# A change to a kernel

A Trainium2 kernel in raw Bass. Each change is traced through the code before it is run; then its result is given, and at the end why.

## The inputs

From the reference program:

~~~python
D_MODEL = 2048
BATCH = 1
SEQ = 1024
DEPTH = 1
MIX_WIDTH = D_MODEL
HEAD_DIM = 64
BLOCK = 128
ROPE_THETA = 10000.0
EPS = 1e-6
NEG_INF = -1e30
A_WIDTH = MIX_WIDTH // 2
A_VDIM = 2 * HEAD_DIM
A_HEADS = A_WIDTH // A_VDIM
A_SUB = HEAD_DIM
B_WIDTH = MIX_WIDTH - A_WIDTH
B_HEADS = B_WIDTH // HEAD_DIM
B_KV_HEADS = B_HEADS // 8
B_GROUP = B_HEADS // B_KV_HEADS
WINDOW = 128
SPLIT_SIZES = (
    A_HEADS * 2 * A_SUB,
    A_HEADS * 2 * A_SUB,
    A_WIDTH,
    A_WIDTH,
    B_HEADS * HEAD_DIM,
    B_KV_HEADS * HEAD_DIM,
    B_KV_HEADS * HEAD_DIM,
    B_WIDTH,
)
PROJ_WIDTH = sum(SPLIT_SIZES)
SPLIT_IDX = tuple(int(i) for i in np.cumsum(SPLIT_SIZES)[:-1])
kernel_name = "hymba_diffattn_swa_sinks_layer"
_drawn_inputs = setup_inputs
def setup_inputs(seed: int = 0) -> dict:
    key = jax.random.key(seed)
    ks = jax.random.split(key, 16)
    f32 = jnp.float32
    x = jax.random.normal(ks[0], (BATCH, SEQ, D_MODEL), f32)
    positions = jnp.broadcast_to(jnp.arange(SEQ, dtype=jnp.int32), (BATCH, SEQ))
    gain = lambda k, shape: 1.0 + 0.05 * jax.random.normal(k, shape, f32)
    return {
        "x": x,
        "positions": positions,
        "norm_w": gain(ks[1], (DEPTH, D_MODEL)),
        "w_in": jax.random.normal(ks[2], (DEPTH, D_MODEL, PROJ_WIDTH), f32) * D_MODEL ** -0.5,
        "q_norm_a": gain(ks[3], (DEPTH, A_SUB)),
        "k_norm_a": gain(ks[4], (DEPTH, A_SUB)),
        "lambda_q1": 0.1 * jax.random.normal(ks[5], (DEPTH, A_SUB), f32),
        "lambda_k1": 0.1 * jax.random.normal(ks[6], (DEPTH, A_SUB), f32),
        "lambda_q2": 0.1 * jax.random.normal(ks[7], (DEPTH, A_SUB), f32),
        "lambda_k2": 0.1 * jax.random.normal(ks[8], (DEPTH, A_SUB), f32),
        "subln_w": gain(ks[9], (DEPTH, A_VDIM)),
        "q_norm_b": gain(ks[10], (DEPTH, HEAD_DIM)),
        "k_norm_b": gain(ks[11], (DEPTH, HEAD_DIM)),
        "sinks": 0.5 * jax.random.normal(ks[12], (DEPTH, B_HEADS), f32),
        "w_out": jax.random.normal(ks[13], (DEPTH, MIX_WIDTH, D_MODEL), f32) * MIX_WIDTH ** -0.5,
    }
def setup_inputs(seed=0):
    import zlib
    import numpy as np
    out = dict(_drawn_inputs(seed))
    spreads = {}
    factors = {'q_norm_a': 2.742,
     'k_norm_a': 3.454,
     'lambda_q1': 200.0,
     'lambda_q2': 2.994,
     'lambda_k2': 4.603,
     'subln_w': 3.179,
     'q_norm_b': 8.0,
     'k_norm_b': 8.0,
     'sinks': 200.0}
    for name, (base, spread) in spreads.items():
        noise = np.random.default_rng([zlib.crc32(name.encode()), seed]).standard_normal(out[name].shape)
        drawn = base * np.exp(spread * noise) if base else spread * noise
        out[name] = __import__('jax').numpy.asarray(drawn.astype(out[name].dtype))
    for name, factor in factors.items():
        out[name] = (out[name] * factor).astype(out[name].dtype)
    return out
~~~

## The kernel

This version passes the check below. Parts that the changes do not touch are left out, as marked.

~~~python
import math
from contextlib import ExitStack
import concourse.bass as bass
import numpy as np
from concourse import mybir
F32 = mybir.dt.float32
F32R = mybir.dt.float32r
I32 = mybir.dt.int32
ALU = mybir.AluOpType
ACT = mybir.ActivationFunctionType
AX = mybir.AxisListType.X
P = 128
D = 2048
S = 1024
HD = 64
HALF = HD // 2
NR = S // P
KT = D // P
AH = 8
BC = 4
AW = 1024
QB0 = 4 * AW
KB0 = QB0 + 1024
VB0 = KB0 + 128
# ... lines 25 to 29 left out
NQ_IN = 4 * (2 + 4 * (AH + BC))
N_AT_A = [1, 1, 1, 1, 2, 2, 2, 2]
KINDS = "A" * AH + "B" * BC
PHASES = [(0, 1), (1, 6), (7, 1), (8, 1), (9, 1), (10, 1), (11, 1), (12, 1)]
SP_PHASES = [(0, 1), (1, 5), (6, 1), (7, 1), (8, 1), (9, 1), (10, 1), (11, 1), (12, 1)]
HALF_K = KT // 2
LEFTS = ["S3", "A12", "S2", "S1", "S4", "A22"]
LEFT_AT = {"S3": (0, 512), "A12": (HALF_K, 0), "S2": (HALF_K, 512), "S1": (0, 0), "S4": (HALF_K, 0), "A22": (0, 512)}
T_OF = {"S3": 1, "S2": 2, "S1": 0, "A22": 3}
# ... lines 39 to 48 left out
    kk, rest = divmod(j - first, every)
    return kk if rest == 0 and 0 <= kk < HALF_K else None
def kind(it):
    return KINDS[it] if 0 <= it < len(KINDS) else None
def proj_kind(it):
    return "O" if it == len(KINDS) else kind(it)
def tile_desc(c, p):
    k, c = c
    if k == "O":
        return dict(kind=k, p=p, T=26 + 2 * BC + p, GT=0, norm=False, turned=True)
    if k == "A":
        return dict(unit=c, p=p, kind=k, T=c * 3 + (2 + min(p, 3)), K=c * 2 + (1 + p), GT=c, w=p,
# ... lines 61 to 68 stand in the diff
    i = i % NR
    unit = it - 1 if back else it
    return dict(i=i, k=k, G=unit * NR + i, unit=unit) if k else None
def uses_of(first_it):
    out = []
    cur, prev, nxt = kind(first_it), kind(first_it - 1), kind(first_it + 1)
    proj = proj_kind(first_it + 1)
    for s in range(16):
        i = s // 2
        turned = []
        if s % 4 < 2 and s >= 4:
# ... lines 80 to 86 stand in the diff
            k, j = (cur, i - 1) if i >= 1 else (prev, NR - 1)
            if k:
                out += [("AT", j, m) for m in range(2 if k == "B" else N_AT_A[j])]
        else:
            k, j = (cur, i - 2) if i >= 2 else (prev, NR - 2 + i)
            if k == "A":
                out.append(("YT", j))
            out += turned
# ... lines 95 to 104 stand in the diff
    return n
_count_bases()
def use_number(name, it, first_it):
    return BASE[first_it] + uses_of(first_it).index(name) + (it - first_it) * len(uses_of(first_it))
def bank_of(name, first_it):
    return (BASE[first_it] + uses_of(first_it).index(name)) % 2
# ... lines 111 to 127 left out
def decoder_layer(nc, x, positions, norm_w, w_in, q_norm_a, k_norm_a, lambda_q1, lambda_k1,
# ... lines 129 to 132 left out
    x2, out2 = x[0], out[0]
    scr_a = nc.dram_tensor("qkv_a_dram", (AH, S, 3 * P), F32).ap()
    scr_q = nc.dram_tensor("q_b_dram", (BC, S, 2 * P), F32).ap()
    scr_kv = nc.dram_tensor("kv_b_dram", (S, 2 * P), F32).ap()
    scr_g = nc.dram_tensor("gates_dram", (AH + 2 * BC, P, S), F32).ap()
    scr_part = nc.dram_tensor("first_product_dram", (512, 1024), F32).ap()
    scr_t = nc.dram_tensor("w_out_sums_dram", (4, 1024, 1024), F32).ap()
    scr_y = nc.dram_tensor("y_dram", (D, S), F32).ap()
    with ExitStack() as ctx:
        def sb(name, shape, dt=F32):
            return ctx.enter_context(nc.sbuf_tensor(name, shape, dt))
        def sem(name):
            return ctx.enter_context(nc.semaphore(name))
        hT_hi = sb("hT_hi", [P, KT, S], F32R)
        hT_lo = sb("hT_lo", [P, KT, S], F32R)
        w_raw = sb("w_raw_sb", [P, 2, 512])
        w_hi = sb("w_hi_sb", [P, 4, 512], F32R)
        w_lo = sb("w_lo_sb", [P, 4, 512], F32R)
        with nc.sbuf_tensor("x_raw_sb", [P, 4 * D], F32) as x_raw_sb:
            x_raw = [x_raw_sb[:, j * D:(j + 1) * D] for j in range(3)]
            norm_rows = x_raw_sb[:, 3 * D:4 * D]
        parts = sb("attention_parts", [P, 8, S], F32R)
        k_dup = [parts[:, 0, :], parts[:, 1, :]]
        v_hi, v_lo = (parts[:, c, :].rearrange("p (n e) -> p n e", n=NR) for c in (2, 3))
        aT_hi, aT_lo = parts[:, 4, :], parts[:, 5, :]
# ... lines 158 to 167 stand in the diff
        ident = sb("ident", [P, P])
        cos_t = sb("cos_t", [P, NR, HALF])
        sin_t = sb("sin_t", [P, NR, HALF])
        head_w = sb("head_w", [P, 4, HD])
# ... lines 172 to 175 left out
        ss_x = sb("ss_x", [P, 2 * NR])
# ... lines 177 to 184 left out
        ss_h = sb("ss_h", [P, 24])
        stage = stage_rows[:, 0:1024].rearrange("p (b c) -> p b c", b=2)
# ... lines 187 to 193 stand in the diff
        p_proj = [ps_a[:, 0, :], ps_a[:, 1, :]]
        p_s = ps_a[:, 2:4, :]
        p_tr = [ps_b[:, 0, :], ps_b[:, 1, :]]
# ... lines 197 to 204 stand in the diff
            comb_chain comb_done at_hi pv_done o_read o_second o_joined o_squared o_pow o_ready b_sum probs_scaled
            out_ready row_summed pp_done
            t_in t_done t_stored a11_hi a11_lo s3_part s3_raw s3_hi s3_lo a12_hi a12_lo s2_part s2_raw s2_hi s2_lo
            s1_part s1_raw s1_hi s1_lo s4_part s4_raw s4_hi s4_lo a22_in a22_hi a22_lo p7_copied u_ready z_ready
            res_added""".split()
# ... lines 210 to 216 stand in the diff
        gate_ld, ystored = pair("gate_ld"), pair("ystored")
        res_in, out_st, p1_in = pair("res_in"), pair("out_st"), pair("p1_in")
        y_in = [sem(f"s_y_in{j}") for j in range(len(Y_PARTS))]
        block = ctx.enter_context(nc.Block())
        def wait(eng, s, value):
            if isinstance(value, int) and value <= 0:
                return
            eng.wait_ge(s, value)
# ... lines 225 to 232 left out
        def proj_tile(it, first, s):
# ... lines 234 to 239 left out
            if p:
                before = tile_desc((nxt, it + 1), p - 1)
            elif first == -1:
                before = KV_TILES[1]
            else:
                before = tile_desc((kind(first), it), 3)
# ... lines 246 to 253 left out
        def norm_block_back(it, first, s, back):
            tb = turned_before(it, first, s - back) if s >= back else None
            return tb if tb and tb[0]["norm"] and tb[2] == 1 else None
        def turned_before(it, first, s):
            d, u, before = proj_tile(it, first, s)
            if s % 4 > 1 or not before["turned"] or d is None and s > 1:
                return None
            name = ("PT", "before", s) if s < 2 else ("PT", s // 4 - 1, s % 2)
            return before, name, s % 2
# ... lines 263 to 270 stand in the diff
                sp.dma_start(w_raw[:, q % 2, :].rearrange("p (k c) -> p k c", k=4), src)\
                  .then_inc(w_in_sem[q % 2], 16)
            def load_quarter_o(p, q):
                Q = NQ_IN + 4 * p + q
                wait(sp, sm["w_lo_ready"], Q - 1)
                src = w_out[0, q * 2 * P:(q + 1) * 2 * P, p * 256:(p + 1) * 256].rearrange("(k r) c -> r k c", k=2)
                sp.dma_start(w_raw[:, Q % 2, :].rearrange("p (k c) -> p k c", k=2), src)\
                  .then_inc(w_in_sem[Q % 2], 16)
            def load_w_out(j):
# ... lines 280 to 284 left out
                if x in T_OF:
                    src = scr_t[T_OF[x], r, n * 512:(n + 1) * 512]
                else:
                    c = 1024 * OUT_OF[x][1] + n * 512
                    src = w_out[0, 1024 + kk * P:1024 + (kk + 1) * P, c:c + 512]
                if j == 0:
                    sp.wait_ge(sm["t_stored"], 64 * 2 * AH)
                wait(sp, sm["w_lo_ready"], Q - 1)
                sp.dma_start(w_raw[:, Q % 2, :], src).then_inc(w_in_sem[Q % 2], 16)
            def load_y(j):
# ... lines 295 to 297 left out
                sp.wait_ge(sm["w_used"], NQ_IN - 4 + (hi - 1) // 4 + 1)
                src = scr_y[lo * P:hi * P, :].rearrange("(k p) t -> p k t", p=P)
                sp.dma_start(hT_lo[:, lo:hi, :].bitcast(F32), src)\
                  .then_inc(y_in[j], 16)
            def load_a22():
# ... lines 303 to 305 left out
                sp.dma_start(hT_lo[:, 0:HALF_K, 512:1024].bitcast(F32), src).then_inc(sm["a22_in"], 16)
# ... lines 307 to 322 left out
            def load_ahead(it, first, s):
# ... lines 324 to 329 left out
                elif k:
                    c = it + (1 + far)
                    load_quarter(c * 4 + (2 + p), q, column(k, c, p))
                elif first == len(KINDS) - 1:
                    load_w_out(q)
                elif s < 4:
# ... lines 336 to 343 stand in the diff
                c = slice(p * P, (p + 1) * P)
                if d["kind"] == "A":
                    dst = scr_a[bass.ds(d["unit"], 1), t, c].rearrange("a (r t) c -> t (a r) c", r=4)
                elif d["kind"] == "B":
                    dst = scr_q[bass.ds(d["unit"] - AH, 1), t, c].rearrange("a (r t) c -> t (a r) c", r=4)
                elif d["kind"] == "O":
                    c = slice((2 * p + b) * P, (2 * p + b + 1) * P)
# ... lines 351 to 357 stand in the diff
                               stage[:, b, :]).then_inc(gstored[b], 16)
            def load_step(nk, unit, i):
                G = unit * NR + i
                if not (isinstance(G, int) and G < 2):
                    wait(sp, sm["v_split"], G - 1)
                t = slice(i * P, (i + 1) * P)
                if nk == "A":
                    wait(sp, stored[i // 4], unit * 48 + 80)
# ... lines 366 to 369 left out
                wait(sp, stored[i // 4], j * 32 + 16 * 28)
                kv = (j // 2) * HD
# ... lines 372 to 376 left out
                sp.dma_start(qkv[:, i % 2, 384:448], scr_kv[t, bass.ds(kv + P, HD)]).then_inc(loaded[i % 2], 16)
            def load_gate(st):
# ... lines 379 to 388 left out
                for r in range(2):
                    dst = gate_y[0:HD, i % 2, r * 256:(r + 1) * 256].rearrange("d (a t) -> d a t", a=2)
                    src = scr_g[bass.ds(j * 2 + AH, 2), r * HD:(r + 1) * HD, t].rearrange("a d t -> d a t")
                    sp.dma_start(dst, src).then_inc(gate_ld[i % 2], 16)
            def store_y(st, it, first):
                i = st["i"]
                t = slice(i * P, (i + 1) * P)
                if st["k"] == "A":
                    wait(sp, sm["tp_free"], use_number(("YT", i), it, first) + 1)
# ... lines 398 to 401 left out
                for r in range(2):
                    dst = scr_y[bass.ds((st["unit"] - AH) * 256 + AW, 256), t]\
                        .rearrange("(a r d) t -> r d a t", a=2, r=2)[r]
                    sp.dma_start(dst, gate_y[0:HD, i % 2, r * 256:(r + 1) * 256].rearrange("d (a t) -> d a t", a=2))\
# ... lines 406 to 420 stand in the diff
                     (sink_t[:, :], sinks.partition_broadcast(P)[:, 0, :])]
            sp.dma_start(pos_i[:, :], positions[0].rearrange("(r p) -> p r", p=P),
                          allow_slow_non_contiguous=True).then_inc(sm["pos_in"], 16)
            sp.dma_start(qkv[:, 1, 384:384 + HALF], inv_freq.partition_broadcast(P)[:, 0, :]).then_inc(sm["pos_in"], 16)
            for n, w in enumerate((lambda_q1, lambda_k1, lambda_q2, lambda_k2)):
                sp.dma_start(qkv[:, 0, n * HD:(n + 1) * HD], w.partition_broadcast(P)[:, 0, :])\
# ... lines 427 to 439 stand in the diff
                for s in range(16):
                    i = s // 2
                    d, u, before = proj_tile(it, first, s)
# ... lines 443 to 496 left out
            def load_res(e):
                if e >= 2:
                    sp.wait_ge(out_st[e % 2], 16 * (e // 2))
                sp.dma_start(x_buf[e % 2].rearrange("p (r c) -> p r c", r=4), part(x2, e)).then_inc(res_in[e % 2], 16)
# ... lines 501 to 521 left out
                sp.wait_ge(ystored[b], 8 * NR * (AH + 2 * BC))
# ... lines 523 to 566 stand in the diff
                    else:
# ... lines 568 to 575 stand in the diff
                for s in range(16):
                    i = s // 2
                    d, u, before = proj_tile(it, first, s)
                    if d:
                        split_w(Q0 + (s + 2), (s + 2) % 4)
# ... lines 581 to 689 left out
            def hi_v(st, it):
# ... lines 691 to 695 left out
                act.activation(v_hi[:, i, 0:w], qkv[:, i % 2, lo:lo + w], ACT.Copy).then_inc(sm["v_hi_ready"], 1)
# ... lines 697 to 704 left out
            def exp_b(st, j):
# ... lines 706 to 709 left out
                for r in range(2):
                    for p in range(2):
                        n = 2 * r + p
                        ins = act.activation(expd[:, st["i"] % 2, n * 256 + lo:n * 256 + 256],
                                             p_s[:, r, p * 256 + lo:p * 256 + 256], ACT.Exp,
# ... lines 715 to 728 stand in the diff
                out_work(j)
        @block.tensor
        def _(pe):
            def three(dst, a_hi, a_lo, b_hi, b_lo, start, stop):
                pe.matmul(dst, a_hi, b_hi, start=start, stop=False)
                pe.matmul(dst, a_hi, b_lo, start=False, stop=False)
                return pe.matmul(dst, a_lo, b_hi, start=False, stop=stop)
            def bank_free(n):
                wait(pe, sm["tp_free"], n - 1)
            def quarter(d, u, q, b, before):
                part_o = d["kind"] == "O"
# ... lines 740 to 746 stand in the diff
                if part_o:
                    for k in range(2):
                        w, kk = slice(k * 256 + b * P, k * 256 + (b + 1) * P), 2 * q + k
                        if d["p"] == 0 and b == 0:
                            wait(pe, sm["a11_lo"], kk + 1)
                        mm = three(p_proj[b], w_hi[:, q, w], w_lo[:, q, w], a11(hT_hi, kk), a11(hT_lo, kk),
                                   kk == 0, kk == HALF_K - 1)
                else:
                    for k in range(4):
                        w, kk = slice(k * P, (k + 1) * P), 4 * q + k
                        t = slice(b * 512, (b + 1) * 512)
                        mm = three(p_proj[b], w_hi[:, q, w], w_lo[:, q, w], hT_hi[:, kk, t], hT_lo[:, kk, t],
                                   kk == 0, kk == KT - 1)
                if b:
                    mm.then_inc(sm["w_used"], 1)
                elif q == 3:
                    mm.then_inc(sm["pp_done"], 1)
            def turn_tile(d, b, n, bank):
                wait(pe, pp_copied[b], d["T"] + 1)
                bank_free(n)
                for r in range(4):
                    mm = pe.transpose(p_tr[bank][:, r * P:(r + 1) * P], stage[:, b, r * P:(r + 1) * P], ident[:, :])
                mm.then_inc(sm["tp_done"], 1)
# ... lines 770 to 878 left out
            def body(it, first):
                for s in range(16):
# ... lines 881 to 911 left out
                    if tb:
                        turn_tile(tb[0], tb[2], use_number(tb[1], it, first), bank_of(tb[1], first))
# ... lines 914 to 916 left out
                        values(back1, it, first)
# ... lines 918 to 952 stand in the diff
            for j in range(16, last[0]):
                out_tile(j)
            for r in range(4):
                for j in last:
                    if r == 0:
                        pe.wait_ge(sm["w_lo_ready"], NQ_OUT + j + 1)
                        left_ready(j)
                    mm = out_rows(j, r)
                mm.then_inc(sm["row_summed"], 1)
        @block.vector
        def _(dve):
# ... lines 964 to 968 left out
            def tt(o, a, b, op):
                return dve.tensor_tensor(o, a, b, op)
            def split_w(Q, b4, w=512):
# ... lines 972 to 981 stand in the diff
                dst = (slice(None), slice(4 * g, 4 * g + 4), slice(r * P, (r + 1) * P))
                tt(hT_lo[dst], ps_b[:, g, :].rearrange("p (k t) -> p k t", k=4), hT_hi[dst].bitcast(F32), ALU.subtract)\
# ... lines 984 to 997 stand in the diff
            link(dve.tensor_copy(pos_f[:, :], pos_i[:, :]))
            link(tt(ang3, pos_f[:, :].unsqueeze(2).to_broadcast([P, NR, HALF]),
                    qkv[:, 1, 384:384 + HALF].unsqueeze(1).to_broadcast([P, NR, HALF]), ALU.mult))
# ... lines 1001 to 1008 left out
            for table, quarter_turn in ((cos_t, 0.25), (sin_t, 0.0)):
# ... lines 1010 to 1012 left out
                src = ang
                for c in parts:
                    link(dve.scalar_tensor_tensor(t2, turns, -c, src, ALU.mult, ALU.add))
                    src = t2
# ... lines 1017 to 1021 left out
            link(tt(prod, lv[:, :, 0, :], lv[:, :, 1, :], ALU.mult))
            dve.tensor_reduce(neg_lam[:, 0:2], prod, AX, ALU.add).then_inc(sm["lam_sum"], 1)
# ... lines 1024 to 1030 stand in the diff
                    dve.wait_ge(sm["a11_hi"], k + 1)
                    tt(a11(hT_lo, k), a11(hT_lo, k).bitcast(F32), a11(hT_hi, k).bitcast(F32), ALU.subtract)\
                        .then_inc(sm["a11_lo"], 1)
            def sum_blocks(it, h, m):
# ... lines 1035 to 1039 left out
                dst, a, b = ((b11, b12, b11), (b12, b22, b12), (b22, b22, b11), (b21, b22, b21))[m]
                tt(dst, a, b, ALU.subtract).then_inc(sm["t_done"], 1)
# ... lines 1042 to 1045 left out
            def raw_s2(kk):
                dve.wait_ge(y_in[(HALF_K + kk) // 2], 16)
                dve.wait_ge(sm["s3_lo"], HALF_K)
# ... lines 1049 to 1054 left out
                tt(s2, s2, operand(hT_hi, "S3", kk).bitcast(F32), ALU.subtract).then_inc(sm["s2_raw"], 1)
# ... lines 1056 to 1140 left out
            def gate(d, b):
                wait(dve, pp_tanh[b], d["GT"] + 1)
                dve.scalar_tensor_tensor(stage[:, b, :], stage[:, b, :], 1.0, p_proj[b], ALU.add, ALU.mult)\
                   .then_inc(pp_gated[b], 1)
            def rows_out(d, b, n, bank):
                dst = rows[:, b, :]
                wait(dve, stored[b], d["T"] * 16)
                if not d["norm"]:
                    wait(dve, sm["tp_done"], n + 1)
                    dve.tensor_copy(dst, p_tr[bank]).then_inc(sm["tp_free"], 1)
                    return
                seq = d["K"] * 2 + b
                wait(dve, sm["sq_ready"], seq + 1)
                wait(dve, sm["rs_ready"], seq * 3)
                dve.tensor_reduce(ss_h[:, 0:8], p_tmp.rearrange("p (g c) -> p g c", g=8), AX, ALU.add)\
                   .then_inc(sm["ss_ready"], 1)
                x3 = dst.rearrange("p (g c) -> p g c", g=8)
                tt(x3, p_tr[bank].rearrange("p (g c) -> p g c", g=8),
                   head_w[:, d["w"], :].unsqueeze(1).to_broadcast([P, 8, HD]), ALU.mult)\
                    .then_inc(sm["tp_free"], 1)
            def rotate(d, b, n):
                if not d["norm"]:
                    return
# ... lines 1164 to 1174 stand in the diff
                x4 = dst.rearrange("p (r g c) -> p r g c", r=4, g=4)
                wait(dve, sm["norm_chain"], seq * 3 + 1)
                tt(x4, x4, cs, ALU.mult).then_inc(sm["norm_chain"], 1)
                wait(dve, sm["norm_chain"], seq * 3 + 2)
                tt(x5[:, :, :, 0, :], x5[:, :, :, 0, :], t5[:, :, :, 0, :], ALU.subtract)
                tt(x5[:, :, :, 1, :], x5[:, :, :, 1, :], t5[:, :, :, 1, :], ALU.add)\
                    .then_inc(sm["norm_chain"], 1)
            def max_a(st, c):
# ... lines 1183 to 1187 left out
                tt(last, last, mask[:, P:2 * P], ALU.add).then_inc(sm["masked"], 1)
# ... lines 1189 to 1238 left out
            def combine(st):
# ... lines 1240 to 1247 left out
                dve.scalar_tensor_tensor(expd[:, 1, 0:w], expd[:, 1, 0:w], coef[:, :], expd[:, 0, 0:w],
                                         ALU.mult, ALU.add).then_inc(sm["comb_done"], 1)
            def sum_b(st):
                gb = st["G"] - AH * NR
                wait(dve, sm["sink_exp"], gb + 1)
                tt(sums[:, :], sums[:, :], sink_e[:, :], ALU.add).then_inc(sm["b_sum"], 1)
                wait(dve, sm["b_sum"], gb * 2 + 1)
                dve.reciprocal(inv_sum[:, st["i"] % 2, :], sums[:, :]).then_inc(sm["b_sum"], 1)
            def y_out(st, it, first):
                i = st["i"]
                wait(dve, gate_ld[i % 2], stored_before(st) + (16 if st["k"] == "A" else 32))
                if st["k"] == "A":
                    name, w = ("YT", i), P
                    wait(dve, sm["tp_done"], use_number(name, it, first) + 1)
                    dve.scalar_tensor_tensor(gate_y[:, i % 2, 0:w], p_tr[bank_of(name, first)][:, 0:w], sub_c[:, 1:2],
                                             gate_y[:, i % 2, 0:w], ALU.mult, ALU.mult).then_inc(sm["tp_free"], 1)
                else:
                    wait(dve, sm["o_second"], st["G"] + 1)
                    tt(p_o[0:HD, :], p_o[0:HD, :], o_second_b.bitcast(F32), ALU.add).then_inc(sm["o_joined"], 1)
                    wait(dve, sm["o_joined"], st["G"] - (AH * NR - 1))
# ... lines 1268 to 1281 stand in the diff
                    i = s // 2
                    d, u, before = proj_tile(it, first, s)
# ... lines 1284 to 1341 left out
        def _(pool):
# ... lines 1343 to 1370 left out
            def norms(d, b):
                seq = d["K"] * 2 + b
                wait(pool, sm["ss_ready"], seq + 1)
                inv_rms(ss_h[:, 0:8], ss_h[:, 8:16], ss_h[:, 16:24], 2, sm["rs_ready"], seq * 3)
            def scale_rows(d, b):
                if not d["norm"]:
                    return
                seq = d["K"] * 2 + b
                wait(pool, sm["norm_chain"], seq * 3 + 3)
                wait(pool, sm["rs_ready"], seq * 3 + 3)
                x3 = rows[:, b, :].rearrange("p (g c) -> p g c", g=8)
                pool.tensor_tensor(x3, x3, ss_h[:, 16:24].unsqueeze(2).to_broadcast([P, 8, HD]), ALU.mult)\
                    .then_inc(rst_ready[b], 1)
            def lo_v(st):
# ... lines 1385 to 1387 left out
                dst = v_lo[:, i, :] if k == "A" else v_hi[:, i, HD:P]
                pool.tensor_tensor(dst, qkv[:, i % 2, lo:lo + w], v_hi[:, i, 0:w].bitcast(F32),
                                   ALU.subtract).then_inc(sm["v_split"], 1)
            def s3_step(name):
# ... lines 1392 to 1400 left out
                elif what == "a":
                    pool.wait_ge(sm["s3_part"], k + 1)
                    pool.tensor_tensor(raw, raw, a11(hT_lo, k).bitcast(F32), ALU.add).then_inc(sm["s3_raw"], 1)
                else:
                    pool.wait_ge(sm["s3_hi"], k + 1)
                    pool.tensor_tensor(operand(hT_lo, "S3", k), raw, operand(hT_hi, "S3", k).bitcast(F32), ALU.subtract)\
                        .then_inc(sm["s3_lo"], 1)
            def scale_probs(st):
                i, lo = st["i"], P if st["i"] == 0 else 0
                wait(pool, sm["b_sum"], (st["G"] - AH * NR) * 2 + 2)
# ... lines 1411 to 1419 stand in the diff
                    cur = step_at(i, it, first)
                    back1 = step_at(i - 1, it, first)
# ... lines 1422 to 1424 left out
                    if tb and tb[0]["norm"]:
# ... lines 1426 to 1461 left out
~~~

## The check

Each version is built for the chip and then run in the instruction-level simulator with its race detector on. The run must end, and the outputs must be finite and agree with the reference within bounds. A version can fail by a data race, a semaphore race, a deadlock, NaN or inf, wrong values, a read of memory that it has not written, or a refusal by the build. The simulator fills memory that was never written with NaN and refuses most reads of bytes that still belong to an earlier tile. The race detector takes semaphore waits and drains, with what follows from them, as order. Queue order serves between TensorE's matmuls and transposes, except in the row-tile case below; on another engine it does not order a compute instruction's write after an earlier compute instruction's read, whatever the distance. It also counts as data races, when nothing orders them, two engines on one PSUM bank and 32-partition quadrant, reads included; two matmuls from different row tiles of one tiling mode into one bank and quadrant; and two Pool instructions in which different Q7 cores both read or both write the same 16 partitions, the cores being counted from each operand's start partition. A wait on an engine's compute instruction covers its earlier compute instructions. Most reads of SBUF or PSUM bytes last written under another tensor's name are refused, padding included.

## Change 1, to the kernel above

~~~diff
--- before.py
+++ after.py
@@ -61,8 +61,8 @@
                     norm=p < 2, turned=p < 3)
     return dict(unit=c, p=p, kind=k, T=c * 2 + (26 - 2 * AH + min(p, 2)), K=c * 2 + (17 - 2 * AH + p),
                 GT=c * 2 + (8 - 2 * AH + max(p - 2, 0)), w=2, norm=p < 2, turned=p < 2)
-KV_TILES = [dict(kind="kv", p=0, T=0, K=0, GT=0, w=3, norm=True, turned=True),
-            dict(kind="kv", p=1, T=1, K=1, GT=0, w=3, norm=False, turned=True)]
+KV_TILES = [dict(kind="kv", p=0, T=0, K=0, GT=0, w=3, norm=True, turned=False),
+            dict(kind="kv", p=1, T=1, K=1, GT=0, w=3, norm=False, turned=False)]
 def step_at(i, it, first_it):
     back = i < 0
     k = kind(first_it - 1 if back else first_it)
@@ -80,7 +80,7 @@
             p = s // 4 - 1
             if proj and tile_desc((proj, 0), p)["turned"]:
                 turned.append(("PT", p, s % 2))
-        elif s < 2 and first_it in (-1, len(KINDS)):
+        elif s < 2 and first_it == len(KINDS):
             turned.append(("PT", "before", s))
         if s % 2 == 0:
             out += turned
@@ -95,10 +95,9 @@
             if i + 1 < NR and cur or i + 1 == NR and nxt:
                 out.append(("T", (i + 1) % NR))
     return out
-KV_USES = [("PT", "k", 0), ("PT", "k", 1)]
 BASE = {}
 def _count_bases():
-    n = 32 + len(KV_USES)
+    n = 32
     for it in range(-1, 13):
         BASE[it] = n
         n += len(uses_of(it))
@@ -158,10 +157,14 @@
         kT_lo = [parts[:, 6, :], parts[:, 7, :]]
         o_second_b = parts[0:HD, 1, 0:512]
         q_pair = sb("q_hi_lo", [P, 4 * P], F32R)
+        with nc.sbuf_tensor("w_kv_lo", [P, 4, 512], F32R) as w_kv_lo:
+            pass
         expd = sb("expd", [P, 2, S])
         stage_rows = sb("stage_rows", [P, 4 * 512])
         qkv = sb("qkv_sb", [P, 2, 448])
         gate_y = sb("gate_y", [P, 2, 512])
+        with nc.sbuf_tensor("w_kv_hi", [P, 4, 512], F32R) as w_kv_hi:
+            pass
         tbuf = sb("w_out_sums", [P, 4, 512])
         o_sb = sb("o_sb", [P, 256])
         mask = sb("mask", [P, 2 * P])
@@ -187,7 +190,6 @@
         rows = stage_rows[:, 1024:2048].rearrange("p (b c) -> p b c", b=2)
         u_sum, z_sum = ([x_raw_sb[:, (2 * a + n) * D:(2 * a + n + 1) * D].rearrange("p (r c) -> p r c", r=4)
                          for n in range(2)] for a in range(2))
-        x_slots = x_raw + [expd[:, :, :].rearrange("p a b -> p (a b)"), stage_rows[:, :]]
         x_buf = [expd[:, :, :].rearrange("p a b -> p (a b)"), stage_rows[:, :]]
         ps_a = ctx.enter_context(nc.psum_tensor("ps_a", [P, 4, 512], F32))
         ps_b = ctx.enter_context(nc.psum_tensor("ps_b", [P, 4, 512], F32))
@@ -197,8 +199,16 @@
         p_o = ps_b[:, 2, :]
         p_tmp = ps_b[:, 3, :]
         half_rows = [slice(0, HD), slice(HD, P)]
+        def kv_sums(b):
+            return ps_a[:, 2 * b:2 * b + 2, :].rearrange("p a (r c) -> p (a r) c", r=2)
+        kv_raw = [a.rearrange("p a b -> p (a b)") for a in (w_raw[:, :, :], gate_y[:, :, :])]
+        kv_raw += [stage_rows[:, 0:1024], stage_rows[:, 1024:2048]]
+        def kv_part(Q):
+            return kv_raw[Q // 2][:, (Q % 2) * 512:(Q % 2) * 512 + 512]
+        def kv_weights(a, a_kv, Q):
+            return a[:, Q, :] if Q < 4 else a_kv[:, Q - 4, :]
         names = """consts k_zeros ident_ready par_in lam_in lam_sum lam_exp pos_in ang rope_arg rope_ready
-            x_sq x_pow x_scaled x_hi norm_in
+            x_sq x_pow x_scaled x_hi norm_in kv_summed kv_read
             w_hi_ready w_lo_ready w_used
             tp_done tp_free sq_ready ss_ready norm_chain rs_ready
             t_hi v_hi_ready v_split s_done masked max_ready x_done sink_ready sink_exp
@@ -210,7 +220,8 @@
         sm = {n: sem("s_" + n) for n in names}
         def pair(name):
             return [sem(f"s_{name}{b}") for b in range(2)]
-        x_in = [sem(f"s_x_in{b}") for b in range(5)]
+        x_in = [sem(f"s_x_in{b}") for b in range(3)]
+        w_kv_in = [sem(f"s_w_kv_in{m}") for m in range(4)]
         w_in_sem, pp_copied = pair("w_in"), pair("pp_copied")
         pp_tanh, pp_gated, gstored = pair("pp_tanh"), pair("pp_gated"), pair("gstored")
         rst_ready, stored, loaded = pair("rst_ready"), pair("stored"), pair("loaded")
@@ -263,8 +274,11 @@
         @block.sync
         def _(sp):
             def load_x(r):
-                wait(sp, sm["tp_done"], 4 * (r - 4))
-                sp.dma_start(x_slots[r % 5], x2[r * P:(r + 1) * P, :]).then_inc(x_in[r % 5], 16)
+                wait(sp, sm["tp_done"], 4 * (r - 2))
+                sp.dma_start(x_raw[r % 3], x2[r * P:(r + 1) * P, :]).then_inc(x_in[r % 3], 16)
+            def load_kv(m):
+                src = w_in[0, m * 512:(m + 1) * 512, KB0:KB0 + 256].rearrange("(k r) c -> r k c", k=4)
+                sp.dma_start(kv_raw[m].rearrange("p (k c) -> p k c", k=4), src).then_inc(w_kv_in[m], 16)
             def load_quarter(u, q, col):
                 wait(sp, sm["w_lo_ready"], u * 4 + (q - 1))
                 src = w_in[0, q * 512:(q + 1) * 512, bass.ds(col, P)].rearrange("(k r) c -> r k c", k=4)
@@ -336,8 +350,12 @@
                     for j in range(4):
                         load_w_out(4 * s + 4 + j)
             def store_rows(d, b, n):
+                src = rows[:, b, :]
                 if d["norm"]:
                     wait(sp, rst_ready[b], d["K"] + 1)
+                elif d is KV_TILES[1]:
+                    wait(sp, pp_copied[b], 2)
+                    src = stage[:, b, :]
                 else:
                     wait(sp, sm["tp_free"], n + 1)
                 t, p = slice(b * 512, (b + 1) * 512), d["p"]
@@ -351,7 +369,7 @@
                     dst = scr_part[:, c].rearrange("(r t) c -> t r c", r=4)
                 else:
                     dst = scr_kv[t, c].rearrange("(r t) c -> t r c", r=4)
-                sp.dma_start(dst, rows[:, b, :].rearrange("p (r c) -> p r c", r=4)).then_inc(stored[b], 16)
+                sp.dma_start(dst, src.rearrange("p (r c) -> p r c", r=4)).then_inc(stored[b], 16)
             def store_gate(d, b):
                 wait(sp, pp_gated[b], d["GT"] + 1)
                 sp.dma_start(scr_g[bass.ds(d["GT"], 1), :, b * 512:(b + 1) * 512].rearrange("a p t -> p (a t)"),
@@ -406,15 +424,10 @@
                       .then_inc(ystored[i % 2], 16)
             load_x(0)
             sp.dma_start(norm_rows, norm_w.partition_broadcast(P)[:, 0, :]).then_inc(sm["norm_in"], 16)
-            for r in range(1, 3):
+            for m in range(4):
+                load_kv(m)
+            for r in range(1, NR):
                 load_x(r)
-            for q in range(2):
-                load_quarter(0, q, KB0)
-            for r in range(3, 7):
-                load_x(r)
-            load_quarter(0, 2, KB0)
-            load_x(7)
-            load_quarter(0, 3, KB0)
             pars = [(head_w[:, n, :], w.partition_broadcast(P)[:, 0, :])
                     for n, w in enumerate((q_norm_a, k_norm_a, q_norm_b, k_norm_b))]
             pars += [(sub_c[:, 0:1], subln_w[0].rearrange("(p a) -> p a", a=1)),
@@ -427,13 +440,14 @@
                    .then_inc(sm["lam_in"], 16)
             for dst, src in pars:
                 sp.dma_start(dst, src, allow_slow_non_contiguous=True).then_inc(sm["par_in"], 16)
-            for s in range(8):
-                if s < 4:
-                    load_quarter(1, s, VB0)
-                else:
-                    load_quarter(2, s - 4, 0)
-                if 4 <= s < 6:
-                    store_rows(KV_TILES[0], s - 4, 32 + s - 4)
+            for q in range(2):
+                load_quarter(2, q, 0)
+            for b in range(2):
+                store_rows(KV_TILES[1], b, None)
+            for q in range(2, 4):
+                load_quarter(2, q, 0)
+            for b in range(2):
+                store_rows(KV_TILES[0], b, None)
             sp.wait_ge(sm["lam_sum"], 1)
             sp.wait_ge(sm["rope_arg"], 2)
             def body(it, first):
@@ -523,44 +537,58 @@
         @block.scalar
         def _(act):
             def split_w(Q, b4, w=512):
-                wait(act, w_in_sem[b4 % 2], (Q - b4) * 8 + 16 * (b4 // 2 + 1))
-                wait(act, sm["w_used"], Q - 3)
+                wait(act, w_in_sem[b4 % 2], (Q - b4) * 8 + (16 * (b4 // 2 + 1) - 64))
+                wait(act, sm["w_used"], Q - 7 if isinstance(Q, int) and Q < 12 else Q - 3)
                 act.activation(w_hi[:, b4, 0:w], w_raw[:, b4 % 2, 0:w], ACT.Copy).then_inc(sm["w_hi_ready"], 1)
+            def split_kv(Q):
+                act.wait_ge(w_kv_in[Q // 2], 16)
+                act.activation(kv_weights(w_hi, w_kv_hi, Q), kv_part(Q), ACT.Copy).then_inc(sm["w_hi_ready"], 1)
             def square_x(r):
-                act.wait_ge(x_in[r % 5], 16 * (r // 5 + 1))
-                act.activation(hT_lo[:, :, r * P:(r + 1) * P], x_slots[r % 5].rearrange("p (k t) -> p k t", k=KT),
+                act.wait_ge(x_in[r % 3], 16 * (r // 3 + 1))
+                act.activation(hT_lo[:, :, r * P:(r + 1) * P], x_raw[r % 3].rearrange("p (k t) -> p k t", k=KT),
                                ACT.Square, accum_out=ss_x[:, r:r + 1]).then_inc(sm["x_sq"], 1)
+            def kv_out(b):
+                wait(act, sm["w_used" if b else "kv_summed"], 8 if b else 1)
+                if b:
+                    wait(act, sm["ss_ready"], b)
+                act.activation(gate_y[:, 0, :].rearrange("p (r c) -> p r c", r=4), kv_sums(b)[:, :, 0:P], ACT.Square)\
+                   .then_inc(sm["sq_ready"], 1)
+                act.activation(stage[:, b, :].rearrange("p (r c) -> p r c", r=4), kv_sums(b)[:, :, P:2 * P], ACT.Copy)\
+                   .then_inc(pp_copied[b], 2)
             square_x(0)
-            square_x(1)
             for r in range(NR):
                 for g in range(4):
+                    if r == 0:
+                        split_kv(2 * g)
+                        split_kv(2 * g + 1)
                     act.wait_ge(sm["tp_done"], 4 * r + g + 1)
                     act.activation(hT_hi[:, 4 * g:4 * g + 4, r * P:(r + 1) * P],
                                    ps_b[:, g, :].rearrange("p (k t) -> p k t", k=4), ACT.Copy)\
                        .then_inc(sm["x_hi"], 1)
-                    if g == 1 and r + 2 < NR:
-                        square_x(r + 2)
-                if 1 <= r < 5:
-                    split_w(r - 1, r - 1)
+                if r == 0:
+                    square_x(1)
+                if r + 2 < NR:
+                    square_x(r + 2)
+            kv_out(0)
+            for Q in range(8, 10):
+                split_w(Q, Q % 4)
+            kv_out(1)
             act.wait_ge(sm["rope_arg"], 2)
             act.activation(cos_t[:, :, :], cos_t[:, :, :], ACT.Sin).then_inc(sm["rope_ready"], 1)
             act.activation(sin_t[:, :, :], sin_t[:, :, :], ACT.Sin).then_inc(sm["rope_ready"], 1)
             act.wait_ge(sm["lam_sum"], 1)
             act.activation(neg_lam[:, 2:4], neg_lam[:, 0:2], ACT.Exp).then_inc(sm["lam_exp"], 1)
             def stage_free(before, b, it, first):
-                if before is None:
-                    return
-                if before is KV_TILES[0]:
-                    wait(act, rst_ready[b], before["K"] + 1)
+                if before is KV_TILES[1]:
+                    wait(act, stored[b], 32)
                 elif before["turned"]:
-                    n = (use_number(("PT", before["p"], b), it, first) if before is not KV_TILES[1]
-                         else BASE[-1] + b)
+                    n = use_number(("PT", before["p"], b), it, first)
                     wait(act, sm["tp_free"], n + 1)
                 else:
                     wait(act, gstored[b], before["GT"] * 16 + 16)
             def evacuate(d, before, u, it, first):
                 for b in range(2):
-                    wait(act, sm["w_used" if b else "pp_done"], u * 4 + 4 if b else u + 1)
+                    wait(act, sm["w_used" if b else "pp_done"], u * 4 + 4 if b else u - 1)
                     stage_free(before, b, it, first)
                     if d["turned"]:
                         act.activation(stage[:, b, :], p_proj[b], ACT.Copy).then_inc(pp_copied[b], 1)
@@ -568,8 +596,7 @@
                         act.activation(stage[:, b, :], p_proj[b], ACT.Tanh, scale=0.5).then_inc(pp_tanh[b], 1)
             def square_heads(d, n, bank, b):
                 wait(act, sm["tp_done"], n + 1)
-                if not (isinstance(d["K"], int) and d["K"] == 0 and b == 0):
-                    wait(act, sm["norm_chain"], d["K"] * 6 + 3 * b)
+                wait(act, sm["norm_chain"], d["K"] * 6 + 3 * b)
                 act.activation(p_tmp, p_tr[bank], ACT.Square).then_inc(sm["sq_ready"], 1)
             def body(it, first):
                 Q0 = (it + 1) * 16 + 8
@@ -715,14 +742,6 @@
                                              bias=neg_max[:, n:n + 1], accum_out=sums[:, n:n + 1])
                     ins.then_inc(sm["x_done"], 1)
                 act.activation(sink_e[:, :], neg_max[:, 4:8], ACT.Exp).then_inc(sm["sink_exp"], 1)
-            for s in range(8):
-                if s >= 2:
-                    split_w(s + 2, (s + 2) % 4)
-                u = s // 4
-                if s % 4 == 3:
-                    evacuate(KV_TILES[u], KV_TILES[0] if u else None, u, -1, -1)
-                if 4 <= s < 6:
-                    square_heads(KV_TILES[0], 32 + s - 4, (32 + s - 4) % 2, s - 4)
             iterations(act, body)
             for j in range(18, len(OUT_TILES)):
                 split_w(NQ_OUT + j, j % 4)
@@ -740,7 +759,10 @@
                 if b == 0:
                     wait(pe, sm["w_lo_ready"], u * 4 + (q + 1))
                 if q == 0 and before is not None:
-                    if before["turned"]:
+                    if before is KV_TILES[1]:
+                        wait(pe, pp_copied[0], 2)
+                        wait(pe, sm["kv_read"], 1)
+                    elif before["turned"]:
                         wait(pe, pp_copied[b], before["T"] + 1)
                     else:
                         wait(pe, pp_gated[b], before["GT"] + 1)
@@ -918,35 +940,37 @@
                     nk = cur["k"] if cur and i + 1 < NR else kind(first + 1) if i + 1 == NR else None
                     if nk:
                         turn_qk(nk, (i + 1) % NR, it, first)
-            def first_half_k(q, g):
-                if g == 0:
-                    pe.wait_ge(sm["w_lo_ready"], q + 1)
-                if q == g == 0:
-                    pe.wait_ge(sm["tp_free"], 2 * NR)
-                w, kk = slice(g * P, (g + 1) * P), 4 * q + g
-                return three(p_proj[0], w_hi[:, q, w], w_lo[:, q, w], hT_hi[:, kk, 0:512], hT_lo[:, kk, 0:512],
-                             kk == 0, kk == KT - 1)
-            pe.wait_ge(sm["ident_ready"], 2)
-            for r in range(NR):
-                pe.wait_ge(sm["x_scaled"], r + 1)
+            def turn_x(r):
                 for g in range(4):
                     n = 4 * r + g
+                    pe.wait_ge(sm["x_scaled"], n + 1)
                     wait(pe, sm["tp_free"], n - 3)
                     for k in range(4):
                         f = (4 * g + k) * P
-                        mm = pe.transpose(ps_b[:, g, k * P:(k + 1) * P], x_slots[r % 5][:, f:f + P], ident[:, :])
+                        mm = pe.transpose(ps_b[:, g, k * P:(k + 1) * P], x_raw[r % 3][:, f:f + P], ident[:, :])
                     mm.then_inc(sm["tp_done"], 1)
-                    if r >= NR // 2:
-                        mm = first_half_k(r - NR // 2, g)
-            mm.then_inc(sm["pp_done"], 1)
-            pe.wait_ge(sm["tp_free"], 4 * NR)
-            for s in range(8):
-                u = s // 4
-                if u:
-                    quarter(KV_TILES[u], u, s % 4, 0, KV_TILES[0])
-                quarter(KV_TILES[u], u, s % 4, 1, KV_TILES[0] if u else None)
-                if 4 <= s < 6:
-                    turn_tile(KV_TILES[0], s - 4, 32 + s - 4, s % 2)
+            def kv_rows(r, half):
+                dst = ps_a[:, r // 2, (r % 2) * 256:(r % 2) * 256 + 256]
+                t = slice(r * P, (r + 1) * P)
+                for kk in range(half * HALF_K, (half + 1) * HALF_K):
+                    Q, c = kk // 2, slice(kk % 2 * 256, kk % 2 * 256 + 256)
+                    if kk % 4 == 0:
+                        pe.wait_ge(sm["tp_free"], 4 * r + kk // 4 + 1)
+                    if r == 0:
+                        pe.wait_ge(sm["w_lo_ready"], Q + 1)
+                    mm = three(dst, hT_hi[:, kk, t], hT_lo[:, kk, t], kv_weights(w_hi, w_kv_hi, Q)[:, c],
+                               kv_weights(w_lo, w_kv_lo, Q)[:, c], kk == 0, kk == KT - 1)
+                    if r == NR - 1 and kk % 2:
+                        mm.then_inc(sm["w_used"], 1)
+                if half and r == 3:
+                    mm.then_inc(sm["kv_summed"], 1)
+            pe.wait_ge(sm["ident_ready"], 2)
+            turn_x(0)
+            for r in range(NR):
+                kv_rows(r, 0)
+                if r + 1 < NR:
+                    turn_x(r + 1)
+                kv_rows(r, 1)
             pe.wait_ge(sm["k_zeros"], 2)
             iterations(pe, body)
             last = range(len(OUT_TILES) - 4, len(OUT_TILES))
@@ -972,10 +996,16 @@
                 wait(dve, sm["w_hi_ready"], Q + 1)
                 tt(w_lo[:, b4, 0:w], w_raw[:, b4 % 2, 0:w], w_hi[:, b4, 0:w].bitcast(F32), ALU.subtract)\
                     .then_inc(sm["w_lo_ready"], 1)
+            def split_kv(Q):
+                dve.wait_ge(sm["w_hi_ready"], Q + 1)
+                tt(kv_weights(w_lo, w_kv_lo, Q), kv_part(Q), kv_weights(w_hi, w_kv_hi, Q).bitcast(F32), ALU.subtract)\
+                    .then_inc(sm["w_lo_ready"], 1)
             def scale_x(r):
                 dve.wait_ge(sm["x_pow"], 3 * (r + 1))
-                dve.scalar_tensor_tensor(x_slots[r % 5], x_slots[r % 5], ss_x[:, r:r + 1], norm_rows, ALU.mult, ALU.mult)\
-                   .then_inc(sm["x_scaled"], 1)
+                for g in range(4):
+                    c = slice(g * 512, (g + 1) * 512)
+                    dve.scalar_tensor_tensor(x_raw[r % 3][:, c], x_raw[r % 3][:, c], ss_x[:, r:r + 1], norm_rows[:, c],
+                                             ALU.mult, ALU.mult).then_inc(sm["x_scaled"], 1)
             def x_low(r, g):
                 n = 4 * r + g
                 dve.wait_ge(sm["x_hi"], n + 1)
@@ -984,14 +1014,28 @@
                     .then_inc(sm["tp_free"], 1)
             dve.wait_ge(sm["norm_in"], 16)
             scale_x(0)
-            scale_x(1)
             for r in range(NR):
                 for g in range(4):
+                    if r == 0:
+                        split_kv(2 * g)
+                        split_kv(2 * g + 1)
                     x_low(r, g)
-                if r + 2 < NR:
-                    scale_x(r + 2)
-                if 2 <= r < 6:
-                    split_w(r - 2, r - 2)
+                if r + 1 < NR:
+                    scale_x(r + 1)
+            def kv_heads(b):
+                dve.wait_ge(sm["sq_ready"], b + 1)
+                wait(dve, pp_copied[b], 2)
+                wait(dve, sm["rs_ready"], b * 3)
+                dve.tensor_reduce(ss_h[:, 0:8], gate_y[:, 0, :].rearrange("p (g c) -> p g c", g=8), AX, ALU.add)\
+                   .then_inc(sm["ss_ready"], 1)
+                weights = head_w[:, 3, :].unsqueeze(1).to_broadcast([P, 2, HD]).unsqueeze(1).to_broadcast([P, 4, 2, HD])
+                tt(rows[:, b, :].rearrange("p (r h c) -> p r h c", r=4, h=2),
+                   kv_sums(b)[:, :, 0:P].rearrange("p r (h c) -> p r h c", h=2), weights, ALU.mult)\
+                    .then_inc(sm["kv_read"], 1)
+            dve.wait_ge(sm["par_in"], 16 * 6)
+            kv_heads(0)
+            for Q in range(8, 10):
+                split_w(Q, Q % 4)
             ang = qkv[:, 1, 128:384]
             ang3 = ang.rearrange("p (r f) -> p r f", r=NR)
             dve.wait_ge(sm["pos_in"], 32)
@@ -1024,7 +1068,6 @@
             dve.wait_ge(sm["lam_exp"], 1)
             link(tt(neg_lam[:, 4:5], neg_lam[:, 3:4], neg_lam[:, 2:3], ALU.subtract))
             link(dve.tensor_scalar(neg_lam[:, 5:6], neg_lam[:, 4:5], LAM_INIT, None, ALU.subtract))
-            dve.wait_ge(sm["par_in"], 16 * 6)
             link(dve.tensor_scalar(sub_c[:, 1:2], sub_c[:, 0:1], 0.5 * (1 - LAM_INIT), None, ALU.mult))
             def a11_low(*ks):
                 for k in ks:
@@ -1164,11 +1207,16 @@
                 seq = d["K"] * 2 + b
                 dst = rows[:, b, :]
                 x5 = dst.rearrange("p (r h f c) -> p r h f c", r=4, h=2, f=2)
-                t5 = p_tmp.rearrange("p (r h f c) -> p r h f c", r=4, h=2, f=2)
+                tmp = gate_y[:, 1, :] if d is KV_TILES[0] else p_tmp
+                t5 = tmp.rearrange("p (r h f c) -> p r h f c", r=4, h=2, f=2)
                 r4 = slice(4 * b, 4 * b + 4)
                 sn = sin_t[:, r4, :].unsqueeze(2).to_broadcast([P, 4, 2, HALF])
                 cs = cos_t[:, r4, :].unsqueeze(2).to_broadcast([P, 4, 4, HALF])
-                wait(dve, sm["tp_free"], n + 1)
+                if d is KV_TILES[0]:
+                    wait(dve, sm["kv_read"], b + 1)
+                    wait(dve, sm["norm_chain"], 3 * b)
+                else:
+                    wait(dve, sm["tp_free"], n + 1)
                 wait(dve, sm["ss_ready"], seq + 1)
                 tt(t5[:, :, :, 0, :], x5[:, :, :, 1, :], sn, ALU.mult)
                 tt(t5[:, :, :, 1, :], x5[:, :, :, 0, :], sn, ALU.mult).then_inc(sm["norm_chain"], 1)
@@ -1268,14 +1316,10 @@
                     dve.scalar_tensor_tensor(gate_y[0:HD, i % 2, :], p_o[0:HD, :], 0.5, gate_y[0:HD, i % 2, :],
                                              ALU.mult, ALU.mult).then_inc(sm["o_read"], 2)
             dve.wait_ge(sm["consts"], 8)
-            for s in range(8):
-                if s >= 2:
-                    split_w(s + 2, (s + 2) % 4)
-                if s == 4:
-                    dve.wait_ge(sm["rope_ready"], 2)
-                if 4 <= s < 6:
-                    rows_out(KV_TILES[0], s - 4, 32 + s - 4, s % 2)
-                    rotate(KV_TILES[0], s - 4, 32 + s - 4)
+            kv_heads(1)
+            dve.wait_ge(sm["rope_ready"], 2)
+            for b in range(2):
+                rotate(KV_TILES[0], b, None)
             def body(it, first):
                 Q0 = (it + 1) * 16 + 8
                 for s in range(16):
@@ -1411,9 +1455,9 @@
                 part = expd[:, i % 2, :].rearrange("p (n s) -> p n s", n=4)[:, :, lo:256]
                 pool.tensor_tensor(part, part, inv_sum[:, i % 2, :].unsqueeze(2).to_broadcast([P, 4, 256 - lo]),
                                    ALU.mult).then_inc(sm["probs_scaled"], 1)
-            for s in range(4, 6):
-                norms(KV_TILES[0], s - 4)
-                scale_rows(KV_TILES[0], s - 4)
+            for b in range(2):
+                norms(KV_TILES[0], b)
+                scale_rows(KV_TILES[0], b)
             def body(it, first):
                 for s in range(16):
                     i = s // 2
~~~

### Trace

1. Hunks in order.
- `KV_TILES` become `turned=False`; the "before" uses of phase -1 and `KV_USES` go, so `BASE[-1]` is 32.
- `w_kv_lo` and `w_kv_hi` (8 KiB each) are opened and closed ahead of `expd` and `tbuf`.
- `x_slots` goes; x uses three slots of `x_raw`.
- `kv_sums`, `kv_raw`, `kv_part` and `kv_weights` are added, with semaphores `kv_summed`, `kv_read` and `w_kv_in`.
- SP: `load_x` waits differently, `load_kv` is new, and `store_rows` may read `stage`.
- ACT: `split_w` constants, `split_kv`, `kv_out`, `stage_free`, `evacuate` and the prologue change.
- PE: `turn_x` and `kv_rows` replace two projected tiles.
- DVE: `scale_x` runs in quarters; `kv_heads` is new and `rotate` is altered; the `par_in` wait is earlier.
- Pool: only the prologue loop bounds change.

2. Do the weights land where they are read? `load_kv(m)` puts row block 4m+k at column 256k of `kv_raw[m]`. For kk=0: Q=0, c=0. For kk=7: Q=3, m=1, second half, c=256, which is k=3. For kk=15: Q=7, m=3, second half, c=256. All agree. Each m has its own `w_kv_in`, waited at 16. Columns 0:128 are K and 128:256 are V, since `VB0 = KB0 + 128`.

3. Are x slots overwritten early? `load_x(3)` waits `tp_done` 4, so all four groups of transposes of r=0 are done, and they follow its square and scale through `x_sq`, `x_pow` and `x_scaled`. `load_x(7)` waits 20, which is rows 0 to 4; slot 1 last held r=4. `x_in[r % 3]` values are 16, 32, 48, and loads sharing a slot are separated by `tp_done`.

4. Can the x loop lock? ACT squares r=0, splits Q=0..7 among its copies, then squares 1 and 2. DVE scales 0, splits the same Q in the same order, runs `x_low(0, g)`, then scales 1, which needs only `square_x(1)` and Pool. PE's `turn_x(1)` waits `x_scaled` 5 and `tp_free` 1. `kv_rows(0, 0)` needs `w_lo_ready` 4 and `tp_free` 2. For r=7, `x_low(7, 3)` needs `turn_x(7)`, issued before `kv_rows(6, 1)`. The order has no cycle.

5. PSUM: r=0 and r=1 share bank 0. Does r=1's start flag harm r=0? Group 0 finishes in `kv_rows(0, 1)` before `kv_rows(1, 0)` starts. The Trainium skill says in its PSUM page that such a start clears bits and not data, so finished sums remain. Each group is 256 columns of one bank.

6. Bank conflicts: `kv_out(0)` waits `kv_summed` 1, after r=3, and reads banks 0 and 1 while PE fills 2 and 3. `kv_heads(0)` reads banks 0 and 1 after `pp_copied[0]` 2, so ACT's two reads are over. `kv_out(1)` waits `w_used` 8, the last matmul of r=7. The first `quarter` writes `p_proj` only after `wait(pe, pp_copied[0], 2)` and `wait(pe, sm["kv_read"], 1)`, releasing both banks for either b. Scores use banks 2 and 3 much later: their data pass through `stored[0]` 80, hence `rst_ready`, `rotate` and, earlier on DVE, `kv_heads(1)`.

7. Weight counts. `split_w(8, 0)`: 64+16-64 = 16. Q=9: 16. Q=10: 32. Q=12: 48. SP fills these by one 16 per quarter from Q=8. `w_used` for Q=8..11 is 1..4, the release of `w_hi` slots 0..3 at r=7; Q=12 waits 9, which is 8 plus one body quarter. `evacuate` for u=2 waits `pp_done` 1 and `w_used` 12, both right. Body starts splitting at Q0+2 = 10, after 8 and 9.

8. Scratch reuse. `kv_out(0)` overwrites `gate_y[:, 0, :]` and `stage`, once raw weights. DVE and ACT reads of them precede `w_lo_ready` 8, which PE awaited before `kv_summed`. `kv_out(1)` rewrites the square only after `ss_ready` 1. `rotate` uses `gate_y[:, 1, :]`, with `norm_chain` 3 before b=1. Gate loads read `scr_g`, whose stores follow `pp_gated`, later than `rotate` on DVE; the body of `load_gate` is left out.

9. Aliases. `expd` is 2·1024·4 bytes, as is `w_kv_lo`; `tbuf` is 4·512·4, as is `w_kv_hi`. The closed context repeats the `x_raw_sb` and `parts` form. First `expd` writes come from exponentials that follow PE scores, after `kv_rows`. Could SP fill `tbuf` too soon? Its prologue has already waited `pp_copied[1]` 2, behind `w_used` 8. Might B's first block read `expd` columns under the old name? A's last blocks use a width up to 1024 and precede B; the transposes themselves are left out.

10. Norm chain. `kv_heads(0)` gives `ss_ready` 1; Pool `norms` raises `rs_ready` to 3, and `kv_heads(1)` waits that before rewriting `ss_h[:, 0:8]`. Pool's `scale_rows` for b=0 needs `norm_chain` 3 from `rotate`, which DVE reaches after `kv_heads(1)`, and that needs only `norms` of b=0. No cycle. The first body tile has K=1: `square_heads` waits 6 and `rows_out` waits `rs_ready` 6.

11. Stores. `pp_copied[b]` jumps by 2, so the first A tile (T=2) waits 3. `stored[b]` gets 16 from V and 16 from K. `stage_free` and `rows_out` both wait 32, the full sum. `load_step` at unit 0 waits 80, five stores. ACT's wait for 32 in the body rests on DVE and Pool prologue work and SP prologue issue, none of it behind that ACT step.

12. Operands. `kv_heads` multiplies PSUM `[P,4,2,64]` by a broadcast SBUF weight: one PSUM input and three free dims, the same rank as the `t5` products. `ss_h` groups are r·2+h in both layouts. `par_in` 96 is issued after `load_x(7)`, which does not depend on that DVE wait. Index 3 is `k_norm_b`.

13. Transpose counter: the first body use is n=32 in bank 0 and waits `tp_free` 31; bank 0's last x use, n=28, is covered. `turned_before` returns None for `KV_TILES[1]`, agreeing with `uses_of(-1)`.

14. Open places in left-out lines: whether SP's body picks `store_gate` by `before["turned"]`, where the rope temporaries lie (a place in `gate_y` would meet `kv_out(1)`), and what the zeroing of `parts` waits for, now that `x_scaled` counts to 32 and slot 0 is used until r=6. Nothing printed shows a failure there.

15. Weighing: no printed line yields a fault. The riskiest new access is the reuse of `ps_a` banks 0 and 1 by the first body quarter, closed by `wait(pe, sm["kv_read"], 1)`. The forecast is a pass, with the doubt lying in the unseen waits of step 14; a race or a hang would be the likely form of failure.

Verdict before the run: it passes the check (chance of passing: 69 in 100).

### Result

The version passed the check. It also gave the right result on a Trainium2 chip.

## Why change 1 passed

A near version deadlocked:

~~~text
DeadlockException: Deadlock detected!
simulate(): machine quiescent with 44 timeline(s) still parked — deadlock:
  core 0 I-109: parked on SemWait { wait: SyncWait { sync_type: semaphore, id: 119, ant_name: Some("s_w_lo_ready"), wait_mode: sem_ge_imm, wait_value: Some(15), wait_reg: None }, receive_overhead_ns: 0 }
  core 0 I-12192: parked on SemWait { wait: SyncWait { sync_type: semaphore, id: 118, ant_name: Some("s_w_hi_ready"), wait_mode: sem_ge_imm, wait_value: Some(15), wait_reg: None }, receive_overhead_ns: 7 }
[cut]
~~~

From that version to this one:

~~~diff
--- before.py
+++ after.py
@@ -549,5 +549,5 @@
                                ACT.Square, accum_out=ss_x[:, r:r + 1]).then_inc(sm["x_sq"], 1)
             def kv_out(b):
-                wait(act, sm["kv_summed"], b + 1)
+                wait(act, sm["w_used" if b else "kv_summed"], 8 if b else 1)
                 if b:
                     wait(act, sm["ss_ready"], b)
@@ -961,7 +961,7 @@
                     mm = three(dst, hT_hi[:, kk, t], hT_lo[:, kk, t], kv_weights(w_hi, w_kv_hi, Q)[:, c],
                                kv_weights(w_lo, w_kv_lo, Q)[:, c], kk == 0, kk == KT - 1)
-                    if r == NR - 1 and kk % 2 and kk < KT - 1:
+                    if r == NR - 1 and kk % 2:
                         mm.then_inc(sm["w_used"], 1)
-                if half and r % 4 == 3:
+                if half and r == 3:
                     mm.then_inc(sm["kv_summed"], 1)
             pe.wait_ge(sm["ident_ready"], 2)
~~~

The change could most easily break in the `w_used` count that the prologue hands to the body. `if r == NR - 1 and kk % 2:` fires for kk = 1, 3, ..., 15, so the prologue gives 8. The body relies on it: `evacuate` for u = 2 waits `u * 4 + 4` = 12, which is 8 plus that tile's four quarters.

The near version added `kk < KT - 1`, spending the last matmul's increment on `kv_summed`. Its prologue gave 7, and four quarters made 11. A twelfth increment needs Q = 12 with b = 1. That quarter first waits `pp_copied[1]` at `before["T"] + 1` = 3, which `evacuate` supplies only after its own wait for 12. ACT and PE then wait on each other.

The message fits. ACT had split Q = 13 at s = 3 and not Q = 14, so `w_hi_ready` stopped at 14; the body's call of `evacuate` is left out, but the removed prologue loop also split first and then evacuated at `s % 4 == 3`. The wait for `s_w_hi_ready` 15 is DVE's split of Q = 14; the one for `s_w_lo_ready` 15 is likely SP's load of Q = 16. Both are downstream; the ACT and PE waits are not in the printed part.

The present version gives the last matmul to `w_used`, and `kv_out(1)` reads completion from `w_used` 8. The deciding rule comes from the code's own counts.

The trace in hindsight. Step 7 decided the case: "Q=12 waits 9, which is 8 plus one body quarter" and `w_used` 12 for u = 2 both recount correctly, and they are the counts that the near version missed by one. Step 6 has the matching `w_used` 8 for `kv_out(1)`.

Step 14 rested on left-out lines: the choice of `store_gate`, the place of the rope temporaries and the wait before zeroing `parts`. Steps 8 and 9 leaned partly on such lines, for `load_gate` and for the transposes and width of A's last blocks. The pass settles those doubts for the check only; on the chip, only a right result was seen.

To carry over. When a prologue that feeds a running semaphore count is rewritten, count its increments by hand, the last loop trip included, and compare the total with the first body waits whose constants assume it.
